# A two-direction gated layer followed by windowed attention with sinks

A Trainium2 kernel in Tile, and a series of changes to it. Each change is traced through the code, then its result is given.

The kernel keeps the activations feature-major in two SBUF tiles, x[0] to x[7], for 512 latent and 256 context tokens, and updates them in place through two layers. Matmul operands are split into a high and a low F32R part, and `mm3` adds three of the four products in PSUM. Layer 0 loops over four heads with pools sb0 and ps0; layer 1 uses sb1 and ps1 and loops over four groups of four query blocks, where `front` computes scores and probabilities, `back` applies V and the gate, and generators interleave the next group's projections with the previous group's output projection. Weights arrive by DMA from the sync queue, matmuls run on the tensor engine, and vector, scalar and GPSIMD engines share the elementwise work. Order between engines comes from tracked reads and writes of tiles, and slots of one tag pass from tile to tile in the order in which the code first writes them.

## The inputs

The reference program's inputs, by name, type and shape:

~~~text
x: float32 [1, 512, 1024]
c: float32 [1, 1024]
ctx: float32 [1, 256, 1024]
c_ctx: float32 [1024]
ada_w: float32 [2, 1024, 3072]
ada_b: float32 [2, 3072]
norm_g: float32 [2, 1024]
ml_w_in: float32 [1, 1024, 8208]
ml_gate_b: float32 [1, 4, 4]
ml_head_g: float32 [1, 2048]
ml_w_out: float32 [1, 2048, 1024]
at_w_in: float32 [1, 1024, 2560]
at_q_g: float32 [1, 64]
at_k_g: float32 [1, 64]
at_sink: float32 [1, 16]
at_w_out: float32 [1, 1024, 1024]
sc_w_in: float32 [0, 1024, 4096]
sc_conv_w: float32 [0, 3, 1024]
sc_conv_b: float32 [0, 1024]
sc_w_out: float32 [0, 1024, 1024]
hg_w_in: float32 [0, 1024, 5120]
hg_f_b: float32 [0, 2, 1024]
hg_lb: float32 [0, 2, 2, 1024]
hg_head_g: float32 [0, 1024]
hg_w_out: float32 [0, 1024, 1024]
~~~

## The kernel

This version passes the check below. Parts that the changes do not touch are left out, as marked.

~~~python
from contextlib import ExitStack
import concourse.bass as bass
import concourse.tile as tile
from concourse import mybir
from concourse.masks import make_identity
from concourse._compat import with_exitstack
F32 = mybir.dt.float32
F32R = mybir.dt.float32r
BF16 = mybir.dt.bfloat16
I32 = mybir.dt.int32
AF = mybir.ActivationFunctionType
ALU = mybir.AluOpType
AX = mybir.AxisListType
P = 128
D = 1024
KT = D // P
TL = 512
TC = 256
T = TL + TC
EPS = 1e-6
NH0 = 4
MAGIC = 196608.0
CLAMP = 30.0
NEG = -30000.0
BIG = -(2.0**100)
RS0 = 1.34 * 2.0**62
PASSES = ((0, 0), (0, 1), (1, 0))
@with_exitstack
def hybrid_kernel(ctx: ExitStack, tc: tile.TileContext, a: dict, out: bass.AP, dbg=None):
    nc = tc.nc
    ve, se, ge, te, sy = nc.vector, nc.scalar, nc.gpsimd, nc.tensor, nc.sync
    dbg = dbg or {}
    sb = ctx.enter_context(tc.tile_pool(name="sb", bufs=1))
    dr = ctx.enter_context(tc.tile_pool(name="dr", bufs=1, space=bass.MemoryType.DRAM))
    sb0 = tc.alloc_tile_pool(name="sb0", bufs=1, reuse_waits="tile")
    ps0 = tc.alloc_tile_pool(name="ps0", bufs=1, space=bass.MemoryType.PSUM, reuse_waits="tile")
    cnt = [0]
    def mk(pool, shape, dt, tag, bufs=1, name=None):
        cnt[0] += 1
        return pool.tile(shape, dt, tag=tag, bufs=bufs, name=f"{name or tag}{cnt[0]}")
    def t_(shape, dt, tag, bufs=1):
        return mk(sb, shape, dt, tag, bufs)
    def t0(shape, dt, tag, bufs=1):
        return mk(sb0, shape, dt, tag, bufs)
    def big(name):
        return mk(ps0, [P, 1024], F32, "big", 3, name)
    def ch(name):
        return mk(ps0, [P, 1024], F32, "ch", 1, name)
    def tmp(n=T, dt=F32):
        return t0([P, n], dt, "tmp", 5)
    def f32(ap):
        return ap.bitcast(F32)
    def copy(eng, dst, src):
        if eng is se:
            se.copy(dst, src)
        else:
            eng.tensor_copy(dst, src)
    def split(src, hi, lo, he=None, le=None):
        copy(he or se, hi, src)
        return (le or ve).tensor_sub(lo, src, f32(hi))
    def tri(dst, src, d, nb):
        sgn = 1 - 2 * d
        ge.affine_select(out=dst, in_=src, pattern=[[0, nb], [sgn, P]], compare_op=ALU.is_ge,
                         fill=NEG, base=0, channel_multiplier=-sgn)
    vga, vgb = t0([P, 3072], F32, "vga"), t0([P, 3072], F32, "vgb")
    c2 = vga[:, 0:2048].rearrange("p (v k) -> p v k", v=2)
    crow = t0([P, 1792], F32, "pb")
    for v in range(2):
        sy.dma_start(crow[32 * v : 32 * v + 1, 0:D], a["cc"][v : v + 1])
    stage = [vga[:, 2048:3072]] + [vgb[:, 1024 * i : 1024 * i + 1024] for i in range(3)]
    qkp = t0([P, 6144], F32, "qkp")
    stage += [qkp[:, 1024 * i : 1024 * i + 1024] for i in range(6)] + [t0([P, 1024], F32, "qkt")]
    def ada0(i):
        st = stage[i % 11]
        sy.dma_start(st, a["ada"][0, i // 2, :, 1 - i % 2])
        return st
    adab = t_([P, 2, 3, KT], F32, "adab")
    sy.dma_start(adab, a["adab"])
    ng = t_([P, 2, KT], F32, "ng")
    sy.dma_start(ng, a["ng"])
    st0 = [ada0(i) for i in range(2)]
    def load_x():
        xs = [t_([P, 4, T], F32, n) for n in ("xa", "xb")]
        for j in range(KT):
            sy.dma_start(xs[j // 4][:, j % 4], a["xin"][:, j])
        return xs, [xs[j // 4][:, j % 4] for j in range(KT)]
    _, x = load_x()
    hg = t_([P, 16], F32, "hg")
    sy.dma_start(hg, a["hg"])
    gb = t_([P, 1], F32, "gb")
    sy.dma_start(gb, a["gb"])
    ones = t0([P, P], F32, "ones")
    ge.memset(ones, 1.0)
    zero = tmp()[:, 0:P]
    ge.memset(zero, 0.0)
    onesr = t_([P, P], F32R, "onesr")
    ve.tensor_copy(onesr, ones)
    zeror = t0([P, P], F32R, "zeror")
# ... lines 99 to 111 left out
    ve.tensor_scalar(bp1, adab[:, :, 1], 1.0, None, op0=ALU.add)
    def load_w(src, le=None, he=None, raw=None):
        if raw is None:
            raw = t_([P, 1024], F32, "wraw", 2)
        sy.dma_start(raw, src)
        hi = t_([P, 1024], F32R, "whi", 3)
        lo = t_([P, 1024], F32R, "wlo", 3)
        split(raw, hi, lo, he, le)
        return [w.rearrange("p (k c) -> p k c", k=4) for w in (hi, lo)]
    def load_unit(arr, le=None):
        return [load_w(arr[hf], le) for hf in range(2)]
    def after(*insts):
        st = ExitStack()
        for i in insts:
            st.enter_context(tc.issue_after(getattr(i, "ins", i)))
        return st
    def mm3(outs, w, ms, first, last):
        for i, (s, m) in enumerate(PASSES):
            for o, mv in zip(outs, ms):
                te.matmul(o, w[s], mv[m], start=first and i == 0, stop=last and i == 2)
    def rsqrt(dst, v, y, w, prev=None):
        if prev is not None:
            with after(prev):
                tbl = se.preload_act_table_set("natural_log_exp_and_others")
            with after(tbl):
                se.activation(y, v, AF.Ln)
        else:
            se.activation(y, v, AF.Ln)
        exp = se.activation(y, y, AF.Exp, scale=-0.5)
        ve.tensor_mul(w, y, y)
        ve.scalar_tensor_tensor(w, w, -0.5, v, ALU.mult, ALU.mult)
        return exp, ve.scalar_tensor_tensor(dst, w, 1.5, y, ALU.add, ALU.mult)
    def dots(layer, part, j, src, c2, vecs=(0, 1), pool=()):
        for v in vecs:
            if v in pool:
                ge.tensor_mul(src, src, c2[:, v])
                se.activation(src, src, AF.Copy, accum_out=modc[:, layer, part, j, v : v + 1])
                continue
            junk = t0([P, 1024], BF16, "junk", 1)
            ve.tensor_tensor_reduce(
                out=junk, in0=src, in1=c2[:, v], scale=1.0, scalar=0.0,
                op0=ALU.mult, op1=ALU.add, accum_out=modc[:, layer, part, j, v : v + 1])
    def mod_fix(layer, part, j, nv=2):
        m = modc[:, layer, part, j, 0:nv]
        if part == 1:
            ve.tensor_scalar(m, m, bp1[:, layer, j : j + 1], ng[:, layer, j : j + 1], op0=ALU.add, op1=ALU.mult)
        else:
            ve.tensor_scalar(m, m, adab[:, layer, part, j : j + 1], None, op0=ALU.add)
    HL = HC = None
    def hparts(k, lat=True, cx=True):
        r = []
        if lat:
            r.append((HL[:, 0, k], HL[:, 1, k]))
        if cx:
            r.append((HC[:, 0, k], HC[:, 1, k]))
        return r
# ... lines 168 to 186 left out
    HL = t_([P, 2, KT, TL], F32R, "HL")
    HC = t_([P, 2, KT, TC], F32R, "HC")
# ... lines 189 to 236 left out
    negM_d = dr.tile([64, T], F32, name="negM_d")
    mexp_d = dr.tile([64, T], F32, name="mexp_d")
    gcol = t0([P, 6, 8], F32, "gcol")
    ebcol = t0([P, 6, 8], F32, "ebcol")
    def gates(pg):
# ... lines 242 to 252 left out
        ve.tensor_sub(f, f, t2)
        def scan(dst, src, op):
            for r, (c0, l0) in ((slice(0, 32), (slice(TL, T), slice(0, TL))),
                                (slice(32, 64), (slice(T - 1, TL - 1, -1), slice(TL - 1, None, -1)))):
                ve.tensor_tensor_scan(dst[r, c0], src[r, c0], src[r, c0], 0.0, op0=op, op1=ALU.bypass)
                last = dst[r, T - 1 : T] if r.start == 0 else dst[r, TL : TL + 1]
                ve.tensor_tensor_scan(dst[r, l0], src[r, l0], src[r, l0], last, op0=op, op1=ALU.bypass)
# ... lines 260 to 274 left out
        for src, dst in ((f, gcol), (i_, ebcol)):
# ... lines 276 to 279 left out
            for d in range(2):
                gates.last = ve.tensor_copy(dst[:, :, 4 * d : 4 * d + 4], p3[:, :, 32 * d : 32 * d + 4])
    def proj_ft(unit, f, name):
        pb = big(name)
        for k in range(KT):
            hi, lo = unit[k // 4]
            c = slice(f * P, (f + 1) * P)
            mm3((pb[:, 0:TL], pb[:, TL:T]), (hi[:, k % 4, c], lo[:, k % 4, c]), hparts(k), k == 0, k == KT - 1)
        return pb
    def q_k(h):
        qkp = t0([P, 6144], F32R, "qkp")
        v = qkp.rearrange("p (m f t) -> p m f t", m=4, f=2)
        for u in range(2):
            unit = load_unit(a["w0"][h, u])
            for f in range(2):
                pb = proj_ft(unit, f, "pqk")
                split(pb[:, 0:T], v[:, 2 * u, f], v[:, 2 * u + 1, f])
        return qkp, v
# ... lines 298 to 312 left out
    def decay(h, s, qkp):
# ... lines 314 to 317 left out
        def col(t, b, d):
            return t[:, b, 4 * d + h : 4 * d + h + 1]
        def rows(d):
            nM[d] = t0([P, T], F32, f"bc{d}")
            sy.dma_start(nM[d], negM_d[32 * d + h : 32 * d + h + 1].partition_broadcast(P))
            sy.dma_start(rowt[32 * d : 32 * d + 1], mexp_d[32 * d + h : 32 * d + h + 1])
            nD[d] = tmp()
            tri(nD[d].rearrange("p (b t) -> p b t", t=P), nM[d].rearrange("p (b t) -> p b t", t=P), d, 6)
        def ebl(d, b, *ranges):
            e = tmp()
            l, r = b * P, (b + 1) * P
            se.activation(e[:, l:r], nD[d][:, l:r], AF.Exp, bias=col(gcol, b, d))
            for lo, hi in ranges:
                se.activation(e[:, lo:hi], nM[d][:, lo:hi], AF.Exp, bias=col(gcol, b, d))
            return e
        def mul(dst, e, d, b, s_ap):
            ve.scalar_tensor_tensor(dst, e, col(ebcol, b, d), s_ap, ALU.mult, ALU.mult)
        n = 0
        def den_split(acc):
            hl = [tmp(T, F32R), tmp(T, F32R)]
            split(acc, hl[0], hl[1])
            return hl
        def den_mm(d, hl):
            nonlocal n
            for i in range(2):
                for lo, hi in ((0, TL), (TL, T)):
                    te.matmul(pd[:, lo:hi], sel[d], hl[i][:, lo:hi], start=(n == 0), stop=(n == 3))
                n += 1
# ... lines 346 to 439 left out
    def pv(vv, pl, s):
        H = s[:, 0 : 4 * T].rearrange("p (e t) -> p e t", e=4)
# ... lines 442 to 470 left out
        return H
    def o_z(h, finish, pre=None):
        if h:
            so_t = t0([P, 1536], F32, "pb")
# ... lines 475 to 478 left out
        for half in range(2):
# ... lines 480 to 498 left out
            yield
    def w_out(h, g, parts, done=None, ws=None):
        for u in range(4):
            hi, lo = ws[u] if ws else load_w(a["wo0"][h, u], ge)
            for f in range(2):
                dt = 2 * u + f
                pb = big("pwo")
                c = slice(f * P, (f + 1) * P)
                for e in range(4):
                    mm3([pb[:, l:r] for _, l, r in parts], (hi[:, e, c], lo[:, e, c]),
                        [(g[0][:, e, l:r], g[1][:, e, l:r]) for _, l, r in parts], e == 0, e == 3)
                for v, l, r in parts:
                    ve.scalar_tensor_tensor(x[dt][:, l:r], pb[:, l:r], modc[:, 0, 2, dt, v : v + 1], x[dt][:, l:r],
                                            ALU.mult, ALU.add)
                if done:
                    done(dt)
            yield
    LAT, CTX = (0, 0, TL), (1, TL, T)
    def run(gen):
        for _ in gen:
            pass
# ... lines 520 to 524 left out
    def mods(n):
        for _ in range(min(n, len(todo))):
            layer, part, j, nv = todo.pop(0)
            st = stage[len(todo) % 2]
            sy.dma_start(st, a["ada"][layer, j, :, part])
            dots(layer, part, j, st, c2, range(nv), pool=(1,) if len(todo) > 18 else ())
            mod_fix(layer, part, j, nv)
    xa = t_([P, 4, T], F32, "xa")
    def keep(e, t, so, l, r):
        ve.scalar_tensor_tensor(xa[:, e], so, 1.0, t, ALU.add, ALU.mult)
    dec = decay(0, s, qkp)
    oz = o_z(0, keep)
    next(dec)
    next(oz)
    with after(gates.last, scores.last):
        mods(4)
    next(oz)
    next(dec)
    mods(6)
    next(oz)
    next(oz)
    pl = next(dec)
    stage[1] = t0([P, 1024], F32, "pb")
    mods(4)
    vgb = t0([P, 3072], F32R, "vgb")
    vv = [t_([P, 6, 512], F32R, "xb"), vgb.rearrange("p (t e) -> p t e", t=6)]
    for _ in v_proj(0, vv):
        mods(3)
    mods(len(todo))
    H = pv(vv, pl, s)
    g = [m.rearrange("p (e t) -> p e t", e=4) for m in (t0([P, 3072], F32R, "vga"), vgb)]
    for e in range(4):
        t = tmp()
        ve.scalar_tensor_tensor(t, xa[:, e], hg[:, e : e + 1], H[:, e], ALU.mult, ALU.mult)
        split(t, g[0][:, e], g[1][:, e])
    xs, x = load_x()
    for h in range(1, NH0):
        qkp, qk = q_k(h)
        wo = w_out(h - 1, g, (LAT, CTX))
        next(wo)
        s = scores(qk)
        dec = decay(h, s, qkp)
        next(dec)
        next(wo)
        next(wo)
        next(dec)
        next(wo)
        vgs = [t0([P, 3072], F32R, n) for n in ("vga", "vgb")]
        vv = [m.rearrange("p (t e) -> p t e", t=6) for m in vgs]
        vp = v_proj(h, vv)
        next(vp)
        pl = next(dec)
        run(vp)
        H = pv(vv, pl, s)
        g = [m.rearrange("p (e t) -> p e t", e=4) for m in vgs]
        def pre(e, so, H=H):
            ve.scalar_tensor_tensor(so, so, 1.0, H[:, e], ALU.add, ALU.mult)
        def gated(e, t, so, l, r, g=g, h=h):
            t = t[:, l:r]
            ve.scalar_tensor_tensor(t, t, hg[:, 4 * h + e : 4 * h + e + 1], so[:, l:r], ALU.mult, ALU.mult)
            split(t, g[0][:, e, l:r], g[1][:, e, l:r])
        run(o_z(h, gated, pre))
    def sums(part, ss):
        _, l, r = part
        def done(dt):
            if dt == 0:
                se.activation(ss, x[0][:, l:r], AF.Square)
            else:
                sq = tmp()[:, 0 : r - l]
                done.last = se.activation(sq, x[dt][:, l:r], AF.Square)
                ve.tensor_add(ss, ss, sq)
        return done
    def norm1(part, ss, h1, prev):
        v, l, r = part
        n = r - l
        pb = ch("pstat")[:, 0:n]
        te.matmul(pb, ones, ss, start=True, stop=True)
        w = tmp()[:, 0:n]
        ve.tensor_scalar(w, pb, 1.0 / D, EPS, op0=ALU.mult, op1=ALU.add)
        rsqrt(ss, w, tmp()[:, 0:n], tmp()[:, 0:n], prev)
        for j in range(KT):
            xr, hf = tmp()[:, 0:n], tmp()[:, 0:n]
            (ge if j % 3 else ve).tensor_mul(xr, x[j][:, l:r], ss)
            ve.tensor_scalar(hf, xr, modc[:, 1, 1, j, v : v + 1], modc[:, 1, 0, j, v : v + 1], op0=ALU.mult, op1=ALU.add)
            split(hf, h1[:, 0, j], h1[:, 1, j])
    ssc, ssl = t0([P, TC], F32, "bc0"), t0([P, TL], F32, "bc1")
    w3a, w3s = t0([P, 6, 4, 256], F32R, "qkp"), t0([P, 3584], F32R, "s")
    w3b = w3s[:, 0:2048].rearrange("p (m k c) -> p m k c", m=2, k=4)
    ws = []
    for u in range(4):
        hi, lo = (w3a[:, 2 * u], w3a[:, 2 * u + 1]) if u < 3 else (w3b[:, 0], w3b[:, 1])
        raw = t_([P, 1024], F32, "wraw", 2)
        sy.dma_start(raw, a["wo0"][3, u])
        split(raw.rearrange("p (k c) -> p k c", k=4), hi, lo)
        ws.append((hi, lo))
    kunit = load_unit(a["w1"][0])
    vunit = [load_w(a["w1"][1, 0])]
    pbt = t0([P, 1792], F32R, "pb")
    raw = t_([P, 1024], F32, "wraw", 2)
    sy.dma_start(raw, a["w1"][1, 1])
    vh = [pbt[:, 0:1024], w3s[:, 2048:3072]]
    split(raw, *vh)
    vunit.append([m.rearrange("p (k c) -> p k c", k=4) for m in vh])
    sums_c, sums_l = sums(CTX, ssc), sums(LAT, ssl)
    run(w_out(3, g, (CTX,), sums_c, ws))
    HC = t_([P, 2, KT, TC], F32R, "HC")
    norm1(CTX, ssc, HC, sums_c.last)
    run(w_out(3, g, (LAT,), sums_l, ws))
    HL = t_([P, 2, KT, TL], F32R, "HL")
    norm1(LAT, ssl, HL, sums_l.last)
    ps0.release()
    sb0.release()
    sb1 = tc.alloc_tile_pool(name="sb1", bufs=1, reuse_waits="tile")
    ps1 = tc.alloc_tile_pool(name="ps1", bufs=1, space=bass.MemoryType.PSUM, reuse_waits="tile")
    def t1(shape, dt, tag, bufs=1):
        return mk(sb1, shape, dt, tag, bufs)
    def tmp1():
        return t1([P, TL], F32, "tmp1", 4)
    def bank(name, tag="b1", bufs=2):
        return mk(ps1, [P, 512], F32, tag, bufs, name)
    sy.dma_start(xs[0][:, :, TL:T], a["cs"])
    cos, sin = xs[0][:, 0:2, TL:T], xs[0][:, 2:4, TL:T]
    def two(ap):
        return ap.rearrange("p (a b) -> p a b", a=2)
    gn = t1([P, 4], F32, "gn")
    sy.dma_start(gn, a["gn"])
    ve.tensor_scalar(gn[:, 0:2], gn[:, 0:2], 0.125, None, op0=ALU.mult)
    snk = t1([P, 16], F32, "snk")
    sy.dma_start(snk, a["snk"].partition_broadcast(P))
    nsnk = t1([P, 16], F32, "nsnk")
    ve.tensor_scalar(nsnk, snk, -1.0, None, op0=ALU.mult)
    bd = t1([P, P], F32, "bd")
    sy.dma_start(bd, a["bd"])
    mraw = t1([P, 3, P], F32, "tmp1", 4)
    ge.memset(mraw, 0.0)
    for i in range(2):
        sgn = 1 - 2 * i
        ge.affine_select(out=mraw[:, 2 * i], in_=mraw[:, 2 * i], pattern=[[sgn, P]], compare_op=ALU.is_ge, fill=BIG,
                         base=0, channel_multiplier=-sgn)
    mask = t1([P, 3, P], F32R, "mask")
    ve.tensor_copy(mask, mraw)
    identr = t1([P, P], F32R, "identr")
    ve.tensor_copy(identr, ident)
    def proj1(unit, cx, dsts):
        for k in range(KT):
            w = unit[k // 4]
            for f, dst in enumerate(dsts):
                c = slice(f * P, (f + 1) * P)
                mm3((dst,), (w[0][:, k % 4, c], w[1][:, k % 4, c]), hparts(k, lat=not cx, cx=cx), k == 0, k == KT - 1)
    def heads4(unit, cx, g0, en):
        n = TC if cx else TL
        pa, pb = bank("Lq")[:, 0:n], bank("Lq")[:, 0:n]
        proj1(unit, cx, (pa, pb))
        qa, qb = t1([P, TL], F32, "qa")[:, 0:n], t1([P, TL], F32, "qb")[:, 0:n]
        s0, s1 = tmp1()[:, 0:n], tmp1()[:, 0:n]
        se.activation(s0, pa, AF.Square)
        se.mul(qa, pa, gn[:, g0 : g0 + 1])
        lastsq = se.activation(s1, pb, AF.Square)
        se.mul(qb, pb, gn[:, g0 + 1 : g0 + 2])
        en.tensor_add(s0, s0, s1)
        return qa, qb, s0, lastsq
    def rope(qa, qb, en):
        t, u = tmp1(), tmp1()
        en.tensor_mul(two(u), two(qb), sin)
        en.tensor_mul(two(t), two(qa), sin)
        en.tensor_mul(two(qa), two(qa), cos)
        en.tensor_mul(two(qb), two(qb), cos)
        ve.tensor_sub(qa, qa, u)
        ve.tensor_add(qb, qb, t)
    def regroup(qa, qb, n):
        hl = dr.tile([2, 64, 4, n], F32, name=f"hl{cnt[0]}")
        hi = t1([P, 2, TL], F32R, "qhi")[:, :, 0:n]
        for o, q in enumerate((qa, qb)):
            lo = q.bitcast(F32R)
            split(q, hi[:, o], lo)
            for m, src in enumerate((hi[:, o], lo)):
                sy.dma_start(hl[m, 32 * o : 32 * o + 32].rearrange("q i t -> (q i) t"), f32(src))
        return hl
    K1 = t1([P, 2, T], F32R, "K1")
    K2 = t1([P, 4, T], F32R, "K2")
    V = t1([P, 6, 4, P], F32R, "V")
    def keys(unit, part):
        v, l, r = part
        n = r - l
        qa, qb, s0, lastsq = heads4(unit, v == 1, 2, ve)
        yield
        pn = bank("Lss")[:, 0:n]
        te.matmul(pn, bd, s0, start=True, stop=True)
        v_, y, w = tmp1()[:, 0:n], tmp1()[:, 0:n], tmp1()[:, 0:n]
        ve.tensor_scalar(v_, pn, 1.0 / 64, EPS, op0=ALU.mult, op1=ALU.add)
        rsqrt(w, v_, y, w, lastsq)
        ve.tensor_mul(qa, qa, w)
        ve.tensor_mul(qb, qb, w)
        if v == 0:
            rope(qa, qb, ve)
        hl = regroup(qa, qb, n)
        for odd in range(2):
            b = 64 * odd
            for dst, m, p in ((K2[:, odd::2, l:r], 1, b), (K2[:, odd::2, l:r], 0, 64 - b), (K1[:, :, l:r], 0, b)):
                ge.dma_start(dst[p : p + 64], hl[m, :, odd::2])
        yield
    def values(unit, blocks):
        for b in blocks:
            pv_ = bank("Lv", "loc", 2)[:, 0:256]
            for k in range(KT):
                hk = [(HL[:, m, k, b * P : (b + 1) * P] if b < 4 else HC[:, m, k, (b - 4) * P : (b - 3) * P])
                      for m in range(2)]
                w = unit[k // 4]
                mm3((pv_,), hk, [(w[0][:, k % 4], w[1][:, k % 4])], k == 0, k == KT - 1)
            p3 = pv_.rearrange("p (g e) -> p g e", g=4)
            split(p3, V[:, b, :, 0:64], V[:, b, :, 64:128])
    def queries(g):
        unit = load_unit(a["w1"][2 + 2 * g], ge if g else ve)
        qa, qb, s0, _ = heads4(unit, False, 0, ge if g else ve)
        yield
        pn = bank("Lss")[:, 0:16]
        for n in range(4):
            te.matmul(pn[:, 4 * n : 4 * n + 4], s0[:, n * P : (n + 1) * P], bd[:, 0:4], start=True, stop=True)
        nrm = t1([P, 3, 16], F32, "nrm", 2)
        v, y, w = nrm[:, 0], nrm[:, 1], nrm[:, 2]
        ve.tensor_scalar(v, pn, 1.0 / 64, EPS, op0=ALU.mult, op1=ALU.add)
        ve.tensor_scalar(y.bitcast(I32), v.bitcast(I32), 1, 0x3FFFFFFF, op0=ALU.logical_shift_right, op1=ALU.bitwise_xor)
        ve.tensor_scalar(y, y, RS0, None, op0=ALU.mult)
        for _ in range(3):
            ve.tensor_mul(w, y, y)
            ve.scalar_tensor_tensor(w, w, -0.5, v, ALU.mult, ALU.mult)
            ve.scalar_tensor_tensor(y, w, 1.5, y, ALU.add, ALU.mult)
        rope(qa, qb, ge if g else ve)
        hl = regroup(qa, qb, TL)
        Q = t1([P, 4, TL], F32R, "Q", 2)
        for m in range(2):
            p = 64 * (m ^ g % 2)
            ge.dma_start(Q[p : p + 64], hl[m])
        yield Q, y
    kc = keys(kunit, CTX)
    next(kc)
    values(vunit, (4, 5))
    vh = t1([P, 2, 4, 256], F32R, "Q", 2)
    raw = t_([P, 1024], F32, "wraw", 2)
    sy.dma_start(raw, a["w1"][1, 1])
    split(raw.rearrange("p (k c) -> p k c", k=4), vh[:, 0], vh[:, 1])
    vunit[1] = (vh[:, 0], vh[:, 1])
    kl = keys(kunit, LAT)
    next(kc)
    next(kl)
    next(kl)
    q0 = queries(0)
    next(q0)
    values(vunit, (0, 1, 2, 3))
    Qs, szs, Gs, wos = {0: next(q0)}, {}, {}, {}
    prow = t_([P, 6, 640], F32, "HC")
    prow2 = t1([P, 2, 640], F32, "prow2")
    prn = [0]
    szt = t1([P, 4, TC], F32, "szt")
    def prob():
        i = prn[0] % 8
        prn[0] += 1
        return prow[:, i] if i < 6 else prow2[:, i - 6]
    def gate_z(g):
        unit = load_unit(a["w1"][3 + 2 * g], ge if g else ve)
        sz = xs[1][:, :, TL:T] if g % 2 else szt
        for half in range(2):
            pz = bank("Lz")
            ts = slice(256 * half, 256 * half + 256)
            for f in range(2):
                for k in range(KT):
                    w = unit[k // 4]
                    c = slice(f * P, (f + 1) * P)
                    mm3((two(pz)[:, f],), (w[0][:, k % 4, c], w[1][:, k % 4, c]), [(HL[:, 0, k, ts], HL[:, 1, k, ts])],
                        k == 0, k == KT - 1)
            t = sz[:, half : 4 : 2]
            se.activation(t, two(pz), AF.Tanh, scale=0.5)
            ve.scalar_tensor_tensor(t, t, 1.0, two(pz), ALU.add, ALU.mult)
            yield sz
    def front(g, n, Q, rq):
        base = slice(0, 64) if g % 2 == 0 else slice(64, 128)
        lo_b, hi_b = max(n - 1, 0), min(n + 1, 3)
        c0, c1 = (lo_b - n + 1) * P, (hi_b - n + 2) * P
        k0, k1 = lo_b * P, (hi_b + 1) * P
        ts = slice(n * P, (n + 1) * P)
        nmx = t1([P, 3, 4], F32, "negm", 3)
        sums = t1([P, 2, 4], F32, "sums", 3)
        pr = [prob() for _ in range(4)]
        for p2 in range(2):
            pc = bank("Lcx", "cx", 1)
            locs = []
            for e in range(2):
                i = 2 * p2 + e
                lc = bank("Lsc", "loc", 2)
                locs.append(lc)
                te.matmul(lc[:, c0:c1], Q[:, i, ts], K2[:, g, k0:k1], start=True, stop=False)
                te.matmul(lc[:, c0:c1], Q[base, i, ts], K1[base, g // 2, k0:k1], start=False, stop=False)
                if 0 < n < 3:
                    lv = lc.rearrange("p (b t) -> p b t", b=2)[:, :, 0:P]
                    te.matmul(lv, identr, mask[:, 0:3:2], start=False, stop=True)
                elif n == 0:
                    te.matmul(lc[:, P : 3 * P], identr, mask[:, 1:3], start=False, stop=True)
                else:
                    te.matmul(lc[:, 0 : 2 * P], identr, mask[:, 0:2], start=False, stop=True)
                dst = pc[:, e * TC : (e + 1) * TC]
                te.matmul(dst, Q[:, i, ts], K2[:, g, TL:T], start=True, stop=False)
                te.matmul(dst, Q[base, i, ts], K1[base, g // 2, TL:T], start=False, stop=True)
                ve.tensor_reduce(nmx[:, 0, i : i + 1], lc[:, c0:c1], axis=AX.X, op=ALU.max, negate=True)
            ve.tensor_reduce(nmx[:, 1, 2 * p2 : 2 * p2 + 2], pc.rearrange("p (e c) -> p e c", e=2),
                             axis=AX.X, op=ALU.max, negate=True)
            h2 = slice(2 * p2, 2 * p2 + 2)
            nm2 = nmx[:, 2, h2]
            ve.tensor_tensor(nm2, nmx[:, 0, h2], nmx[:, 1, h2], op=ALU.min)
            ve.tensor_mul(nm2, nm2, rq[:, 4 * n + 2 * p2 : 4 * n + 2 * p2 + 2])
            ve.tensor_tensor(nm2, nm2, nsnk[:, 4 * g + 2 * p2 : 4 * g + 2 * p2 + 2], op=ALU.min)
            for e in range(2):
                i = 2 * p2 + e
                nm, r = nmx[:, 2, i : i + 1], rq[:, 4 * n + i : 4 * n + i + 1]
                se.activation(pr[i][:, c0:c1], locs[e][:, c0:c1], AF.Exp, bias=nm, scale=r, accum_out=sums[:, 0, i : i + 1])
                se.activation(pr[i][:, 384:640], pc[:, e * TC : (e + 1) * TC], AF.Exp, bias=nm, scale=r,
                              accum_out=sums[:, 1, i : i + 1])
        es = t1([P, 4], F32, "es", 2)
        ve.tensor_add(es, snk[:, 4 * g : 4 * g + 4], nmx[:, 2])
        se.activation(es, es, AF.Exp)
        ve.tensor_add(es, es, sums[:, 0])
        ve.tensor_add(es, es, sums[:, 1])
        ve.reciprocal(es, es)
        for i in range(4):
            for l, r in ([(c0, 640)] if n < 3 else [(c0, c1), (384, 640)]):
                row, k = pr[i][:, l:r], es[:, i : i + 1]
                if i == 0:
                    se.mul(row, row, k)
                else:
                    ve.tensor_scalar(row, row, k, None, op0=ALU.mult)
        return pr
    def back(g, n, pr, sz, G):
        lo_b, hi_b = max(n - 1, 0), min(n + 1, 3)
        c0, c1 = (lo_b - n + 1) * P, (hi_b - n + 2) * P
        ts = slice(n * P, (n + 1) * P)
        po = bank("Lpv", "po", 1)
        blocks = [(c, lo_b + i) for i, c in enumerate(range(c0, c1, P))] + [(384, 4), (512, 5)]
        for bi, (c, kb) in enumerate(blocks):
            pt = bank("LT", "T", 2)
            for i in range(4):
                te.transpose(pt[:, i * P : (i + 1) * P], pr[i][:, c : c + P], ident)
            hl = t1([P, 2, 512], F32R, "PT", 2)
            split(pt, hl[:, 0], hl[:, 1])
            for m in range(2):
                te.matmul(po, V[:, kb, g], hl[:, m], start=(bi == 0 and m == 0), stop=(bi == len(blocks) - 1 and m == 1))
        ot = t1([P, 2, P], F32, "ot")
        o2 = t1([P, 2, P], F32, "o2")
        pov = po.rearrange("p (a b t) -> p a b t", a=2, b=2)
        for e in range(2):
            pp = slice(64 * e, 64 * e + 64)
            se.copy(ot[pp], pov[0:64, :, e])
            ve.tensor_add(o2[pp], ot[pp], pov[64:128, :, e])
        last = (g, n) in LASTS
        en = ve if last else ge
        en.tensor_mul(o2, o2, sz[:, n // 2 : 4 : 2, P * (n % 2) : P * (n % 2) + P])
        split(o2, G[:, 0, :, ts], G[:, 1, :, ts], se if last else ge, en)
    ve.tensor_scalar(modc[:, 1, 2, :, 0:1], modc[:, 1, 2, :, 0:1], 0.5, None, op0=ALU.mult)
    def w_out1(g, G):
        for u in range(2):
            w = [m.rearrange("p a b -> p (a b)").rearrange("p (e c) -> p e c", e=2) for m in load_w(a["wo1"][g, u], ge)]
            for f in range(4):
                dt = 4 * u + f
                pb = bank("Lwo")
                c = slice(f * P, (f + 1) * P)
                for e in range(2):
                    mm3((pb,), (w[0][:, e, c], w[1][:, e, c]), [(G[:, 0, e], G[:, 1, e])], e == 0, e == 1)
                ve.scalar_tensor_tensor(x[dt][:, 0:TL], pb, modc[:, 1, 2, dt, 0:1], x[dt][:, 0:TL], ALU.mult, ALU.add)
            yield
    def w_out_last(G):
        ws = [[m.rearrange("p a b -> p (a b)").rearrange("p (e c) -> p e c", e=2) for m in load_w(a["wo1"][3, u], ge)]
              for u in range(2)]
        for half in range(2):
            ts = slice(256 * half, 256 * half + 256)
            for u, w in enumerate(ws):
                for fp in range(2):
                    pb = bank("Lwo")
                    for b in range(2):
                        c = slice((2 * fp + b) * P, (2 * fp + b + 1) * P)
                        for e in range(2):
                            mm3((two(pb)[:, b],), (w[0][:, e, c], w[1][:, e, c]), [(G[:, 0, e, ts], G[:, 1, e, ts])],
                                e == 0, e == 1)
                    for b in range(2):
                        dt = 4 * u + 2 * fp + b
                        ve.scalar_tensor_tensor(x[dt][:, ts], two(pb)[:, b], modc[:, 1, 2, dt, 0:1], x[dt][:, ts],
                                                ALU.mult, ALU.add)
                        sy.dma_start(out[dt][:, ts], x[dt][:, ts])
                yield
    LASTS = ((3, 1), (3, 3))
    steps = [(g, n) for g in range(4) for n in range(4)]
    z0 = gate_z(0)
    next(z0)
    szs[0] = next(z0)
    pr = front(0, 0, *Qs[0])
    qg = zg = None
    for i, (g, n) in enumerate(steps):
        if n == 0:
            Gs[g] = t1([P, 2, 2, TL], F32R, "G", 2)
            if g < 3:
                qg, zg = queries(g + 1), gate_z(g + 1)
        if i + 1 < len(steps):
            g1 = steps[i + 1][0]
            nxt = front(*steps[i + 1], *Qs[g1])
        back(g, n, pr, szs[g], Gs[g])
        pr = nxt
        if g < 3:
            if n == 0:
                next(qg)
            elif n == 1:
                next(zg)
                Qs[g + 1] = next(qg)
            elif n == 2:
                szs[g + 1] = next(zg)
        if 0 < g < 3 and n >= 2 or g == 3 and n < 2:
            next(wos[g - 1])
        if n == 3 and g < 3:
            wos[g] = w_out1(g, Gs[g])
        if g == 3 and n == 1:
            wos[3] = w_out_last(Gs[3])
        if g == 3 and n >= 2:
            next(wos[3])
        if g == 3 and n == 3:
            run(wos[3])
    ps1.release()
    sb1.release()
def layout(inp):
    import numpy as np
    d = {}
    C = np.ascontiguousarray
    xx = np.concatenate([inp["x"][0], inp["ctx"][0]], 0)
    d["xin"] = C(xx.T.reshape(KT, P, T).transpose(1, 0, 2))
    d["cc"] = C(np.concatenate([inp["c"], inp["c_ctx"][None]], 0))
    d["ada"] = C(inp["ada_w"].transpose(0, 2, 1).reshape(2, 3, KT, P, D).transpose(0, 2, 3, 1, 4))
    d["adab"] = C(inp["ada_b"].reshape(2, 3, KT, P).transpose(3, 0, 1, 2))
    d["ng"] = C(inp["norm_g"].reshape(2, KT, P).transpose(2, 0, 1))
    d["hg"] = C(inp["ml_head_g"][0].reshape(16, P).T)
    def unit(w):
        return w.reshape(2, 4, P, 256).transpose(0, 2, 1, 3).reshape(2, P, 1024)
    w = inp["ml_w_in"][0]
    u0 = []
    for h in range(NH0):
        q, k = w[:, 256 * h : 256 * h + 256], w[:, 1024 + 256 * h : 1280 + 256 * h]
        vv, o, z = (w[:, 2048 * (i + 1) + 512 * h : 2048 * (i + 1) + 512 * h + 512] for i in range(3))
        u0.append([unit(m) for m in (q, k, vv[:, :256], vv[:, 256:], o[:, :256], z[:, :256], o[:, 256:], z[:, 256:])])
    d["w0"] = C(np.array(u0))
    wg = np.zeros((KT, P, P), np.float32)
    gb = np.zeros((P, 1), np.float32)
    g = w[:, 8192:].reshape(KT, P, 4, 4)
    for r, j in ((0, 1), (32, 3), (64, 0), (96, 2)):
        wg[:, :, r : r + 4] = g[:, :, j]
        gb[r : r + 4, 0] = inp["ml_gate_b"][0, j]
    d["wg"] = C(wg.transpose(1, 0, 2).reshape(P, 1024))
    d["gb"] = gb
    d["wo0"] = C(inp["ml_w_out"][0].reshape(4, 4, P, 4, 256).transpose(0, 3, 2, 1, 4).reshape(4, 4, P, 1024))
    w = inp["at_w_in"][0]
    idx = np.arange(64).reshape(2, 32)
    def pick(c0, g):
        cols = [c0 + 64 * (4 * g + i) + idx[o] for o in range(2) for i in range(4)]
        cols = np.array(cols).reshape(2, 4, 32).transpose(0, 2, 1)
        return unit(w[:, cols.reshape(-1)])
    u1 = [pick(1024, 0), unit(w[:, 1280:1536])]
    for g in range(4):
        u1 += [pick(0, g), unit(w[:, 1536 + 256 * g : 1792 + 256 * g])]
    d["w1"] = C(np.array(u1))
    d["wo1"] = C(inp["at_w_out"][0].reshape(4, 2, P, 2, 512).transpose(0, 3, 2, 1, 4).reshape(4, 2, P, 1024))
    qg, kg = inp["at_q_g"][0].reshape(2, 32), inp["at_k_g"][0].reshape(2, 32)
    d["gn"] = C(np.stack([np.repeat(v, 4) for v in (qg[0], qg[1], kg[0], kg[1])], 1))
    d["bd"] = np.tile(np.eye(4, dtype=np.float32), (32, 32))
    d["snk"] = C(inp["at_sink"][0:1])
    t = np.arange(TL)
    freqs = np.power(np.float32(10000.0), -np.arange(16, dtype=np.float32) / np.float32(16))
    ang = np.concatenate([(t // 64).astype(np.float32)[:, None] * freqs, (t % 64).astype(np.float32)[:, None] * freqs], 1)
    d["cs"] = C(np.stack([np.repeat(np.cos(ang).T, 4, 0), np.repeat(np.sin(ang).T, 4, 0)], 1).astype(np.float32).reshape(P, 4, 256))
    return d
def kernel(**inputs):
    import numpy as _np
    import concourse.bacc as _bacc
    from concourse.bass_utils import run_bass_kernel_spmd as _run
    arrays = layout({k: _np.asarray(v) for k, v in inputs.items()})
    nc = _bacc.Bacc("TRN2", target_bir_lowering=False, num_devices=1)
    aps = {k: nc.dram_tensor(k, v.shape, mybir.dt.from_np(v.dtype), kind="ExternalInput").ap() for k, v in arrays.items()}
    o = nc.dram_tensor("out_0_dram", (KT, P, TL), F32, kind="ExternalOutput").ap()
# ... lines 1005 to 1007 left out
    y = r.results[0]["out_0_dram"]
    return _np.ascontiguousarray(y.reshape(D, TL).T)[None]
~~~

## The check

Each version is built for the chip and then run in the instruction-level simulator with its race detector on. The run must end, and the outputs must be finite and agree with the reference within bounds. A version can fail by a data race (a PSUM bank conflict among them), a semaphore race, a deadlock, NaN or inf, wrong values, a read of memory that it has not written, or a refusal by the build. The simulator fills memory that was never written with NaN and refuses most reads of bytes that still belong to an earlier tile. Tile gives a tile its slot at its first write; tiles of one tag take their slots in the order in which the code first writes them, while other ready work may be reordered; a deadlock over slots is found when the kernel is built.

## Change 1, to the kernel above

~~~diff
--- before.py
+++ after.py
@@ -783,16 +783,13 @@
     def gate_z(g):
         unit = load_unit(a["w1"][3 + 2 * g], ge if g else ve)
         sz = xs[1][:, :, TL:T] if g % 2 else szt
-        for half in range(2):
+        for f in range(2):
             pz = bank("Lz")
-            ts = slice(256 * half, 256 * half + 256)
-            for f in range(2):
-                for k in range(KT):
-                    w = unit[k // 4]
-                    c = slice(f * P, (f + 1) * P)
-                    mm3((two(pz)[:, f],), (w[0][:, k % 4, c], w[1][:, k % 4, c]), [(HL[:, 0, k, ts], HL[:, 1, k, ts])],
-                        k == 0, k == KT - 1)
-            t = sz[:, half : 4 : 2]
+            for k in range(KT):
+                w = unit[k // 4]
+                c = slice(f * P, (f + 1) * P)
+                mm3((pz,), (w[0][:, k % 4, c], w[1][:, k % 4, c]), hparts(k, cx=False), k == 0, k == KT - 1)
+            t = sz[:, 2 * f : 2 * f + 2]
             se.activation(t, two(pz), AF.Tanh, scale=0.5)
             ve.scalar_tensor_tensor(t, t, 1.0, two(pz), ALU.add, ALU.mult)
             yield sz
~~~

The change makes gate_z loop over f instead of over token halves, so that each pz holds one feature block for all 512 latent tokens and fills sz[:, 2 * f : 2 * f + 2]. Two things are to be checked: whether sz keeps the layout that back reads with sz[:, n // 2 : 4 : 2], and whether each pz accumulation over 512 columns stays within one PSUM bank.

`back` reads `sz[:, n // 2 : 4 : 2, P * (n % 2) : P * (n % 2) + P]`, so for query block n it takes indices n // 2 and n // 2 + 2, which are token half n // 2 of feature blocks 0 and 1. In the changed loop pz holds feature block f with latent tokens 0 to 511 as columns, and `two(pz)` splits them into halves 0 and 1. `sz[:, 2 * f : 2 * f + 2]` therefore takes half a at index 2 * f + a: f = 0 fills 0 and 1, f = 1 fills 2 and 3. That is the index `back` uses. There are still two yields, and szs[g] is bound at the second, so both features are in place.

`bank("Lz")` is [P, 512] F32, 2048 bytes per partition, and `hparts(k, cx=False)` supplies 512 columns of HL. The Trainium skill, on the page "PSUM — Partial Sum Buffer", limits a matmul output to one 2 KiB bank of 512 fp32 columns, and pz fills exactly one. Its 8 × 3 = 24 matmuls form one group with a single start, and the Tanh reads pz after them.

Verdict: it passes the check.

Result: the version passed the check.

## Change 2, to the kernel above

~~~diff
--- before.py
+++ after.py
@@ -770,7 +770,7 @@
     next(kl)
     q0 = queries(0)
     next(q0)
-    values(vunit, (0, 1, 2, 3))
+    values(vunit, (2, 3))
     Qs, szs, Gs, wos = {0: next(q0)}, {}, {}, {}
     prow = t_([P, 6, 640], F32, "HC")
     prow2 = t1([P, 2, 640], F32, "prow2")
~~~

The change makes the second call of values cover token blocks 2 and 3 instead of 0 to 3. Two things are to be checked: whether every block of V that back reads as V[:, kb, g] has been written by then, and whether the tiles of tag "loc" that values and front share are still granted and released in written order.

V is `t1([P, 6, 4, P], F32R, "V")`, and its only writer is the `split` into `V[:, b, :, 0:64]` and `V[:, b, :, 64:128]` inside `values`. The two calls now pass (4, 5) and (2, 3), so four of the six blocks are written and blocks 0 and 1 never are. For step (0, 0), `back` has lo_b = 0 and hi_b = 1, and its list pairs the two local columns with kb = 0 and kb = 1 before 4 and 5. The first matmul into po reads `V[:, 0, 0]`. sb1 is opened after `sb0.release()`, so those bytes carry at most what a tile of layer 0 left there.

On tag "loc" there are two slots. Each pv_ is freed by the two reads of its `split`, and two fewer pv_ tiles are requested. `front` then needs two lc tiles per head pair, freed by their maxima and Exps, so the grants proceed in written order.

The scores therefore complete, and the kernel breaks at the first product with V in `back(0, 0)`, which takes block 0 unwritten.

Verdict: it reads memory that it has not written, or goes out of bounds.

Result: the version read memory that it had not written, or went out of bounds.

~~~text
RuntimeError: Attempt to read data for sbuf tensor V798_7342 (id: 638) accessed memory that's potentially conflicting with
  - pb661_6399 (line 40, id: 527)
~~~

## Change 3, to the kernel above

~~~diff
--- before.py
+++ after.py
@@ -23,6 +23,7 @@
 CLAMP = 30.0
 NEG = -30000.0
 BIG = -(2.0**100)
+ACTN = 1
 RS0 = 1.34 * 2.0**62
 PASSES = ((0, 0), (0, 1), (1, 0))
 @with_exitstack
@@ -725,7 +726,7 @@
         yield
     def values(unit, blocks):
         for b in blocks:
-            pv_ = bank("Lv", "loc", 2)[:, 0:256]
+            pv_ = bank("Lv", "T", 2)[:, 0:256]
             for k in range(KT):
                 hk = [(HL[:, m, k, b * P : (b + 1) * P] if b < 4 else HC[:, m, k, (b - 4) * P : (b - 3) * P])
                       for m in range(2)]
@@ -749,7 +750,7 @@
             ve.tensor_mul(w, y, y)
             ve.scalar_tensor_tensor(w, w, -0.5, v, ALU.mult, ALU.mult)
             ve.scalar_tensor_tensor(y, w, 1.5, y, ALU.add, ALU.mult)
-        rope(qa, qb, ge if g else ve)
+        rope(qa, qb, ve)
         hl = regroup(qa, qb, TL)
         Q = t1([P, 4, TL], F32R, "Q", 2)
         for m in range(2):
@@ -796,71 +797,63 @@
             se.activation(t, two(pz), AF.Tanh, scale=0.5)
             ve.scalar_tensor_tensor(t, t, 1.0, two(pz), ALU.add, ALU.mult)
             yield sz
+    def span(n):
+        return max(n - 1, 0), min(n + 1, 3)
     def front(g, n, Q, rq):
         base = slice(0, 64) if g % 2 == 0 else slice(64, 128)
-        lo_b, hi_b = max(n - 1, 0), min(n + 1, 3)
-        c0, c1 = (lo_b - n + 1) * P, (hi_b - n + 2) * P
+        lo_b, hi_b = span(n)
         k0, k1 = lo_b * P, (hi_b + 1) * P
+        w = k1 - k0
         ts = slice(n * P, (n + 1) * P)
-        nmx = t1([P, 3, 4], F32, "negm", 3)
-        sums = t1([P, 2, 4], F32, "sums", 3)
-        pr = [prob() for _ in range(4)]
+        nmx = t1([P, 2, 4], F32, "negm", 3)
+        sums = t1([P, 4], F32, "sums", 3)
+        pr = [prob()[:, 0 : w + TC] for _ in range(4)]
         for p2 in range(2):
-            pc = bank("Lcx", "cx", 1)
-            locs = []
+            sc = mk(ps1, [P, 1536], F32, "sc", 1, "Lsc")
             for e in range(2):
                 i = 2 * p2 + e
-                lc = bank("Lsc", "loc", 2)
-                locs.append(lc)
-                te.matmul(lc[:, c0:c1], Q[:, i, ts], K2[:, g, k0:k1], start=True, stop=False)
-                te.matmul(lc[:, c0:c1], Q[base, i, ts], K1[base, g // 2, k0:k1], start=False, stop=False)
+                lc = sc[:, 1024 : 1024 + w] if e else sc[:, 512 - w : 512]
+                te.matmul(lc, Q[:, i, ts], K2[:, g, k0:k1], start=True, stop=False)
+                te.matmul(lc, Q[base, i, ts], K1[base, g // 2, k0:k1], start=False, stop=False)
                 if 0 < n < 3:
-                    lv = lc.rearrange("p (b t) -> p b t", b=2)[:, :, 0:P]
-                    te.matmul(lv, identr, mask[:, 0:3:2], start=False, stop=True)
-                elif n == 0:
-                    te.matmul(lc[:, P : 3 * P], identr, mask[:, 1:3], start=False, stop=True)
+                    te.matmul(lc.rearrange("p (b t) -> p b t", b=3)[:, 0:3:2], identr, mask[:, 0:3:2], start=False, stop=True)
                 else:
-                    te.matmul(lc[:, 0 : 2 * P], identr, mask[:, 0:2], start=False, stop=True)
-                dst = pc[:, e * TC : (e + 1) * TC]
+                    te.matmul(lc, identr, mask[:, 1:3] if n == 0 else mask[:, 0:2], start=False, stop=True)
+                dst = sc[:, 512 + e * TC : 512 + (e + 1) * TC]
                 te.matmul(dst, Q[:, i, ts], K2[:, g, TL:T], start=True, stop=False)
                 te.matmul(dst, Q[base, i, ts], K1[base, g // 2, TL:T], start=False, stop=True)
-                ve.tensor_reduce(nmx[:, 0, i : i + 1], lc[:, c0:c1], axis=AX.X, op=ALU.max, negate=True)
-            ve.tensor_reduce(nmx[:, 1, 2 * p2 : 2 * p2 + 2], pc.rearrange("p (e c) -> p e c", e=2),
-                             axis=AX.X, op=ALU.max, negate=True)
             h2 = slice(2 * p2, 2 * p2 + 2)
-            nm2 = nmx[:, 2, h2]
-            ve.tensor_tensor(nm2, nmx[:, 0, h2], nmx[:, 1, h2], op=ALU.min)
-            ve.tensor_mul(nm2, nm2, rq[:, 4 * n + 2 * p2 : 4 * n + 2 * p2 + 2])
+            both = sc[:, 512 - w : 1024 + w].rearrange("p (e c) -> p e c", e=2)
+            nm2 = nmx[:, 1, h2]
+            ve.tensor_reduce(nmx[:, 0, h2], both, axis=AX.X, op=ALU.max, negate=True)
+            ve.tensor_mul(nm2, nmx[:, 0, h2], rq[:, 4 * n + 2 * p2 : 4 * n + 2 * p2 + 2])
             ve.tensor_tensor(nm2, nm2, nsnk[:, 4 * g + 2 * p2 : 4 * g + 2 * p2 + 2], op=ALU.min)
             for e in range(2):
                 i = 2 * p2 + e
-                nm, r = nmx[:, 2, i : i + 1], rq[:, 4 * n + i : 4 * n + i + 1]
-                se.activation(pr[i][:, c0:c1], locs[e][:, c0:c1], AF.Exp, bias=nm, scale=r, accum_out=sums[:, 0, i : i + 1])
-                se.activation(pr[i][:, 384:640], pc[:, e * TC : (e + 1) * TC], AF.Exp, bias=nm, scale=r,
-                              accum_out=sums[:, 1, i : i + 1])
+                se.activation(pr[i], both[:, e], AF.Exp, bias=nmx[:, 1, i : i + 1], scale=rq[:, 4 * n + i : 4 * n + i + 1],
+                              accum_out=sums[:, i : i + 1])
         es = t1([P, 4], F32, "es", 2)
-        ve.tensor_add(es, snk[:, 4 * g : 4 * g + 4], nmx[:, 2])
+        ve.tensor_add(es, snk[:, 4 * g : 4 * g + 4], nmx[:, 1])
         se.activation(es, es, AF.Exp)
-        ve.tensor_add(es, es, sums[:, 0])
-        ve.tensor_add(es, es, sums[:, 1])
+        ve.tensor_add(es, es, sums)
         ve.reciprocal(es, es)
         for i in range(4):
-            for l, r in ([(c0, 640)] if n < 3 else [(c0, c1), (384, 640)]):
-                row, k = pr[i][:, l:r], es[:, i : i + 1]
-                if i == 0:
-                    se.mul(row, row, k)
-                else:
-                    ve.tensor_scalar(row, row, k, None, op0=ALU.mult)
+            k = es[:, i : i + 1]
+            if i < ACTN:
+                se.mul(pr[i], pr[i], k)
+            else:
+                ve.tensor_scalar(pr[i], pr[i], k, None, op0=ALU.mult)
         return pr
     def back(g, n, pr, sz, G):
-        lo_b, hi_b = max(n - 1, 0), min(n + 1, 3)
-        c0, c1 = (lo_b - n + 1) * P, (hi_b - n + 2) * P
+        lo_b, hi_b = span(n)
+        nl = hi_b - lo_b + 1
         ts = slice(n * P, (n + 1) * P)
         po = bank("Lpv", "po", 1)
-        blocks = [(c, lo_b + i) for i, c in enumerate(range(c0, c1, P))] + [(384, 4), (512, 5)]
-        for bi, (c, kb) in enumerate(blocks):
+        blocks = [(lo_b + j, j, 2 + j) for j in range(nl)] + [(4 + j, nl + j, j) for j in range(2)]
+        for bi, (kb, *at) in enumerate(blocks):
             pt = bank("LT", "T", 2)
             for i in range(4):
+                c = at[i % 2] * P
                 te.transpose(pt[:, i * P : (i + 1) * P], pr[i][:, c : c + P], ident)
             hl = t1([P, 2, 512], F32R, "PT", 2)
             split(pt, hl[:, 0], hl[:, 1])
~~~

The change puts a head pair's local and context scores in one three-bank tile sc, with one maximum and one Exp per head, and moves values to tag "T" and rope to ve. Two things are to be checked: whether back's at[i % 2] offsets match the column order of even and odd heads in pr, and whether every matmul into sc stays inside one bank.

With w local columns, `both` spans sc columns 512 - w to 1024 + w and is cut into two rows of w + 256. The even row holds local scores at 512 - w to 512, then context at 512 to 768. The odd row holds context at 768 to 1024, then local from 1024. Exp copies each row into pr[i], with i % 2 equal to e. In `back`, w is nl * P: local block j sits at block j for even heads and 2 + j for odd ones, context block j at nl + j and j. The tuples `(lo_b + j, j, 2 + j)` and `(4 + j, nl + j, j)` say the same.

A bank holds 512 fp32 columns and w is 256 or 384. The even local output ends at 512, both context outputs lie in 512 to 1024, and the odd local output ends at 1408 at most, so each matmul stays in bank 0, 1 or 2. The mask matmul writes blocks inside lc. The context groups sharing bank 1 run one after the other.

The pool needs b1 2, sc 3, po 1 and T 2, which is 8 banks. Each pv_ on "T" is freed by its `split`, and `rope` on ve computes the same products.

Verdict: it passes the check.

Result: the version passed the check.

## Change 4, on top of change 3

~~~diff
--- before.py
+++ after.py
@@ -608,7 +608,7 @@
             (ge if j % 3 else ve).tensor_mul(xr, x[j][:, l:r], ss)
             ve.tensor_scalar(hf, xr, modc[:, 1, 1, j, v : v + 1], modc[:, 1, 0, j, v : v + 1], op0=ALU.mult, op1=ALU.add)
             split(hf, h1[:, 0, j], h1[:, 1, j])
-    ssc, ssl = t0([P, TC], F32, "bc0"), t0([P, TL], F32, "bc1")
+    ssc, ssl = t0([P, TC], F32, "bc0"), t0([P, 2, TC], F32, "bc1")
     w3a, w3s = t0([P, 6, 4, 256], F32R, "qkp"), t0([P, 3584], F32R, "s")
     w3b = w3s[:, 0:2048].rearrange("p (m k c) -> p m k c", m=2, k=4)
     ws = []
@@ -626,13 +626,11 @@
     vh = [pbt[:, 0:1024], w3s[:, 2048:3072]]
     split(raw, *vh)
     vunit.append([m.rearrange("p (k c) -> p k c", k=4) for m in vh])
-    sums_c, sums_l = sums(CTX, ssc), sums(LAT, ssl)
-    run(w_out(3, g, (CTX,), sums_c, ws))
-    HC = t_([P, 2, KT, TC], F32R, "HC")
-    norm1(CTX, ssc, HC, sums_c.last)
-    run(w_out(3, g, (LAT,), sums_l, ws))
-    HL = t_([P, 2, KT, TL], F32R, "HL")
-    norm1(LAT, ssl, HL, sums_l.last)
+    HC, HL = t_([P, 2, KT, TC], F32R, "HC"), t_([P, 2, KT, TL], F32R, "HL")
+    for part, ss, h1 in ((CTX, ssc, HC), ((0, 0, TC), ssl[:, 0], HL[:, :, :, 0:TC]), ((0, TC, TL), ssl[:, 1], HL[:, :, :, TC:TL])):
+        sums_p = sums(part, ss)
+        run(w_out(3, g, (part,), sums_p, ws))
+        norm1(part, ss, h1, sums_p.last)
     ps0.release()
     sb0.release()
     sb1 = tc.alloc_tile_pool(name="sb1", bufs=1, reuse_waits="tile")
@@ -666,16 +664,20 @@
     ve.tensor_copy(mask, mraw)
     identr = t1([P, P], F32R, "identr")
     ve.tensor_copy(identr, ident)
-    def proj1(unit, cx, dsts):
+    def proj1(unit, h, dsts):
         for k in range(KT):
             w = unit[k // 4]
             for f, dst in enumerate(dsts):
                 c = slice(f * P, (f + 1) * P)
-                mm3((dst,), (w[0][:, k % 4, c], w[1][:, k % 4, c]), hparts(k, lat=not cx, cx=cx), k == 0, k == KT - 1)
-    def heads4(unit, cx, g0, en):
+                mm3((dst,), (w[0][:, k % 4, c], w[1][:, k % 4, c]), [(h[:, 0, k], h[:, 1, k])], k == 0, k == KT - 1)
+    def heads4(unit, cx, g0, en, steps=1):
         n = TC if cx else TL
         pa, pb = bank("Lq")[:, 0:n], bank("Lq")[:, 0:n]
-        proj1(unit, cx, (pa, pb))
+        for i in range(steps):
+            if i:
+                yield
+            ts = slice(n // steps * i, n // steps * (i + 1))
+            proj1(unit, (HC if cx else HL)[:, :, :, ts], (pa[:, ts], pb[:, ts]))
         qa, qb = t1([P, TL], F32, "qa")[:, 0:n], t1([P, TL], F32, "qb")[:, 0:n]
         s0, s1 = tmp1()[:, 0:n], tmp1()[:, 0:n]
         se.activation(s0, pa, AF.Square)
@@ -707,7 +709,7 @@
     def keys(unit, part):
         v, l, r = part
         n = r - l
-        qa, qb, s0, lastsq = heads4(unit, v == 1, 2, ve)
+        qa, qb, s0, lastsq = yield from heads4(unit, v == 1, 2, ve, 2 - v)
         yield
         pn = bank("Lss")[:, 0:n]
         te.matmul(pn, bd, s0, start=True, stop=True)
@@ -736,7 +738,7 @@
             split(p3, V[:, b, :, 0:64], V[:, b, :, 64:128])
     def queries(g):
         unit = load_unit(a["w1"][2 + 2 * g], ge if g else ve)
-        qa, qb, s0, _ = heads4(unit, False, 0, ge if g else ve)
+        qa, qb, s0, _ = yield from heads4(unit, False, 0, ve)
         yield
         pn = bank("Lss")[:, 0:16]
         for n in range(4):
@@ -766,12 +768,14 @@
     split(raw.rearrange("p (k c) -> p k c", k=4), vh[:, 0], vh[:, 1])
     vunit[1] = (vh[:, 0], vh[:, 1])
     kl = keys(kunit, LAT)
+    next(kl)
     next(kc)
+    values(vunit, (0, 1))
     next(kl)
     next(kl)
     q0 = queries(0)
     next(q0)
-    values(vunit, (0, 1, 2, 3))
+    values(vunit, (2, 3))
     Qs, szs, Gs, wos = {0: next(q0)}, {}, {}, {}
     prow = t_([P, 6, 640], F32, "HC")
     prow2 = t1([P, 2, 640], F32, "prow2")
~~~

The change normalises the latent tokens in two halves, makes heads4 a generator with a two-step latent projection, and interleaves kl, kc and values. Two things are to be checked: whether the two "b1" slots and single qa and qb slots can free up in the order kc and kl first write them, and whether columns 0:256 of pa and pb survive the second step's start=True.

The first `next(kl)` writes both Lq tiles of the latent keys in step 0 and stops at the yield in `heads4`. These take both slots of "b1" once the context pair is freed. Then `next(kc)` asks for pn, a third "b1" tile, so it waits for a latent Lq to be released.

A latent Lq is released only after its Square and its `se.mul`. The Square writes s0 of tag "tmp1", whose first write stands behind v_ of kc in code order, and v_ reads pn. The `se.mul` writes qa, a tag with one slot, still held by the qa of kc until `regroup`, after `ve.tensor_mul(qa, qa, w)`; w also derives from pn. So pn needs a "b1" slot, both are held by the latent pair, and that pair's readers need pn.

Step 1 writes only columns 256:512. By the Trainium skill's page "PSUM — Partial Sum Buffer", a start clears written-bits of the bank and leaves data, so columns 0:256, already complete, survive. The slot circle alone stops the build.

Verdict: it deadlocks.

Result: the version deadlocked.

~~~text
DeadlockException: Deadlock detected!
Tile Lss846_7705 (needed by I-7706, InstMatmult from kernel.py::715) is waiting for a slot of tag 'b1' of pool 'ps1' (bufs=2); all of that tag's slots are held by Lq844_7655, Lq845_7656.
Tile whi891_8060 (needed by I-8062, InstTensorCopy from kernel.py::56) is waiting for a slot of tag 'whi' of pool 'sb' (bufs=3); all of that tag's slots are held by whi865_7886, whi868_7892, whi888_8054.
Tile wraw920_8309 (needed by I-8310, InstDMACopy from kernel.py::117) is waiting for a slot of tag 'wraw' of pool 'sb' (bufs=2); all of that tag's slots are held by wraw890_8058, wraw917_8303.
If the tiles on a line above must be live at the same time, raise bufs= for their tag or give some of them another tag.
  line 1002, in kernel: with tile.TileContext(nc) as tc:
~~~

## Change 5, to the kernel above

~~~diff
--- before.py
+++ after.py
@@ -933,16 +933,11 @@
                 Qs[g + 1] = next(qg)
             elif n == 2:
                 szs[g + 1] = next(zg)
-        if 0 < g < 3 and n >= 2 or g == 3 and n < 2:
+        if g and n >= 2:
             next(wos[g - 1])
-        if n == 3 and g < 3:
+        if n == 3:
             wos[g] = w_out1(g, Gs[g])
-        if g == 3 and n == 1:
-            wos[3] = w_out_last(Gs[3])
-        if g == 3 and n >= 2:
-            next(wos[3])
-        if g == 3 and n == 3:
-            run(wos[3])
+    run(wos[3])
     ps1.release()
     sb1.release()
 def layout(inp):
~~~

The change drops the calls of w_out_last, creates w_out1 for group 3 as well and runs it after the loop, and advances wos[2] at n >= 2. Two things are to be checked: whether every part of out is written by a DMA after the last addition to x[dt], and whether wos[2] finishes both its steps before the kernel ends.

The additions of layer 1 to x[dt] are made in `w_out1` and in `w_out_last`. The stores to out stand in `w_out_last` alone, as `sy.dma_start(out[dt][:, ts], x[dt][:, ts])` directly after its addition. The diff removes `wos[3] = w_out_last(Gs[3])`, so that generator is defined but never created. wos[3] is now `w_out1(3, Gs[3])`, whose body loads weights, multiplies, adds into `x[dt][:, 0:TL]` and yields, with no DMA to out. After `run(wos[3])` come only `ps1.release()` and `sb1.release()`. The eight finished x[dt] therefore stay in SBUF, and no part of out is stored after its last addition.

`w_out1` has two steps. With `if g and n >= 2`, wos[2] is advanced at (3, 2) and (3, 3), so u = 0 and u = 1 both run, and `run(wos[3])` completes group 3 after the last `back`. The sums in x are complete.

What is missing is the copy to DRAM: the output tensor keeps the NaN with which the simulator fills memory that was never written, in all 8 × 128 × 512 elements.

Verdict: it produces NaN or inf.

Result: the version produced NaN or inf.

~~~text
output 0 (1, 512, 1024): relative error nan (under 2e-2 is asked for); farthest at (0, 0, 0): nan for 9.881333351135254; 524288 of 524288 elements are not finite
~~~

## Change 6, on top of change 3

~~~diff
--- before.py
+++ after.py
@@ -608,7 +608,7 @@
             (ge if j % 3 else ve).tensor_mul(xr, x[j][:, l:r], ss)
             ve.tensor_scalar(hf, xr, modc[:, 1, 1, j, v : v + 1], modc[:, 1, 0, j, v : v + 1], op0=ALU.mult, op1=ALU.add)
             split(hf, h1[:, 0, j], h1[:, 1, j])
-    ssc, ssl = t0([P, TC], F32, "bc0"), t0([P, TL], F32, "bc1")
+    ssc, ssl = t0([P, TC], F32, "bc0"), t0([P, 2, TC], F32, "bc1")
     w3a, w3s = t0([P, 6, 4, 256], F32R, "qkp"), t0([P, 3584], F32R, "s")
     w3b = w3s[:, 0:2048].rearrange("p (m k c) -> p m k c", m=2, k=4)
     ws = []
@@ -626,13 +626,11 @@
     vh = [pbt[:, 0:1024], w3s[:, 2048:3072]]
     split(raw, *vh)
     vunit.append([m.rearrange("p (k c) -> p k c", k=4) for m in vh])
-    sums_c, sums_l = sums(CTX, ssc), sums(LAT, ssl)
-    run(w_out(3, g, (CTX,), sums_c, ws))
-    HC = t_([P, 2, KT, TC], F32R, "HC")
-    norm1(CTX, ssc, HC, sums_c.last)
-    run(w_out(3, g, (LAT,), sums_l, ws))
-    HL = t_([P, 2, KT, TL], F32R, "HL")
-    norm1(LAT, ssl, HL, sums_l.last)
+    HC, HL = t_([P, 2, KT, TC], F32R, "HC"), t_([P, 2, KT, TL], F32R, "HL")
+    for part, ss, h1 in ((CTX, ssc, HC), ((0, 0, TC), ssl[:, 0], HL[:, :, :, 0:TC]), ((0, TC, TL), ssl[:, 1], HL[:, :, :, TC:TL])):
+        sums_p = sums(part, ss)
+        run(w_out(3, g, (part,), sums_p, ws))
+        norm1(part, ss, h1, sums_p.last)
     ps0.release()
     sb0.release()
     sb1 = tc.alloc_tile_pool(name="sb1", bufs=1, reuse_waits="tile")
@@ -666,16 +664,20 @@
     ve.tensor_copy(mask, mraw)
     identr = t1([P, P], F32R, "identr")
     ve.tensor_copy(identr, ident)
-    def proj1(unit, cx, dsts):
+    def proj1(unit, h, dsts):
         for k in range(KT):
             w = unit[k // 4]
             for f, dst in enumerate(dsts):
                 c = slice(f * P, (f + 1) * P)
-                mm3((dst,), (w[0][:, k % 4, c], w[1][:, k % 4, c]), hparts(k, lat=not cx, cx=cx), k == 0, k == KT - 1)
-    def heads4(unit, cx, g0, en):
+                mm3((dst,), (w[0][:, k % 4, c], w[1][:, k % 4, c]), [(h[:, 0, k], h[:, 1, k])], k == 0, k == KT - 1)
+    def heads4(unit, cx, g0, en, steps=1):
         n = TC if cx else TL
         pa, pb = bank("Lq")[:, 0:n], bank("Lq")[:, 0:n]
-        proj1(unit, cx, (pa, pb))
+        for i in range(steps):
+            if i:
+                yield
+            ts = slice(n // steps * i, n // steps * (i + 1))
+            proj1(unit, (HC if cx else HL)[:, :, :, ts], (pa[:, ts], pb[:, ts]))
         qa, qb = t1([P, TL], F32, "qa")[:, 0:n], t1([P, TL], F32, "qb")[:, 0:n]
         s0, s1 = tmp1()[:, 0:n], tmp1()[:, 0:n]
         se.activation(s0, pa, AF.Square)
@@ -707,9 +709,9 @@
     def keys(unit, part):
         v, l, r = part
         n = r - l
-        qa, qb, s0, lastsq = heads4(unit, v == 1, 2, ve)
+        qa, qb, s0, lastsq = yield from heads4(unit, v == 1, 2, ve, 2 - v)
         yield
-        pn = bank("Lss")[:, 0:n]
+        pn = bank("Lss", "po", 1)[:, 0:n]
         te.matmul(pn, bd, s0, start=True, stop=True)
         v_, y, w = tmp1()[:, 0:n], tmp1()[:, 0:n], tmp1()[:, 0:n]
         ve.tensor_scalar(v_, pn, 1.0 / 64, EPS, op0=ALU.mult, op1=ALU.add)
@@ -736,7 +738,7 @@
             split(p3, V[:, b, :, 0:64], V[:, b, :, 64:128])
     def queries(g):
         unit = load_unit(a["w1"][2 + 2 * g], ge if g else ve)
-        qa, qb, s0, _ = heads4(unit, False, 0, ge if g else ve)
+        qa, qb, s0, _ = yield from heads4(unit, False, 0, ve)
         yield
         pn = bank("Lss")[:, 0:16]
         for n in range(4):
@@ -750,7 +752,7 @@
             ve.tensor_mul(w, y, y)
             ve.scalar_tensor_tensor(w, w, -0.5, v, ALU.mult, ALU.mult)
             ve.scalar_tensor_tensor(y, w, 1.5, y, ALU.add, ALU.mult)
-        rope(qa, qb, ve)
+        rope(qa, qb, ge if g else ve)
         hl = regroup(qa, qb, TL)
         Q = t1([P, 4, TL], F32R, "Q", 2)
         for m in range(2):
@@ -771,7 +773,7 @@
     next(kl)
     q0 = queries(0)
     next(q0)
-    values(vunit, (0, 1, 2, 3))
+    values(vunit, (2, 3))
     Qs, szs, Gs, wos = {0: next(q0)}, {}, {}, {}
     prow = t_([P, 6, 640], F32, "HC")
     prow2 = t1([P, 2, 640], F32, "prow2")
~~~

The change normalises latent tokens in halves, makes heads4 a generator with a two-step latent projection, moves the keys' pn to tag "po", and calls values for blocks 2 and 3. Two things are to be checked: whether the next(kl) calls carry keys through its writes of K1 and K2, and whether every block of V that back reads has been written.

For LAT, v is 0, so `keys` calls `heads4` with 2 steps, and the generator has three yields: one between the two projections, one after `heads4`, one after the DMAs. The code has two `next(kl)` calls. The first ends after projecting columns 0:256. The second runs step 1, the Squares and muls, and stops at the yield before pn. The norm, `rope`, `regroup` and the `ge.dma_start(dst[p : p + 64], hl[m, :, odd::2])` lines never run for the latent part, so columns 0:512 of K1 and K2 stay unwritten; kc fills only 512:768. `front(0, 0)` has k0 = 0 and k1 = 256, and its first score matmul reads `K2[:, g, k0:k1]`, bytes that a tile of sb0 left.

`values` now covers blocks (4, 5) and (2, 3), while `back(0, 0)` reads `V[:, 0, 0]` and `V[:, 1, 0]`. These are unwritten too, a second fault. It is met later, because the product with V takes transposed rows of pr, and pr comes out of `front(0, 0)` after its score matmuls. The read of K2 breaks first.

Verdict: it reads memory that it has not written, or goes out of bounds.

Result: the version read memory that it had not written, or went out of bounds.

~~~text
RuntimeError: Attempt to read data for sbuf tensor K2832_7535 (id: 663) accessed memory that's potentially conflicting with
  - vgb623_5882 (line 41, id: 500)
~~~
